# A change to a kernel

A Trainium2 kernel in Tile. Each change is traced through the code before it is run; then its result is given, and at the end why.

## The inputs

From the reference program:

~~~python
D_MODEL = 1024
BATCH = 1
SEQ = 1024
DEPTH = 1
D_RNN = D_MODEL
RG_HEADS = 4
RG_BLOCK = D_RNN // RG_HEADS
RG_C = 8.0
CONV4_WIDTH = 4
D_CONV = D_MODEL
CONV3_WIDTH = 3
D_FF = ((8 * D_MODEL + 3 * 256 - 1) // (3 * 256)) * 256
PLE_DIM = 256
EPS = 1e-6
IN_SPLITS = (D_RNN, D_RNN, D_CONV, D_CONV, D_CONV, D_MODEL, D_MODEL)
W_IN = sum(IN_SPLITS)
IN_OFFSETS = tuple(int(v) for v in np.cumsum(IN_SPLITS)[:-1])
kernel_name = "hybrid_rglru_shortconv_block"
_drawn_inputs = setup_inputs
def setup_inputs(seed: int = 0) -> dict:
    key = jax.random.key(seed)
    ks = jax.random.split(key, 20)
    def nrm(k, shape, fan_in):
        return jax.random.normal(k, shape, jnp.float32) * (fan_in ** -0.5)
    def gain(k, shape):
        return 1.0 + 0.05 * jax.random.normal(k, shape, jnp.float32)
    def bias(k, shape):
        return 0.02 * jax.random.normal(k, shape, jnp.float32)
    x = jax.random.normal(ks[0], (BATCH, SEQ, D_MODEL), jnp.float32)
    p = jax.random.normal(ks[1], (DEPTH, BATCH, SEQ, PLE_DIM), jnp.float32)
    g_mix = gain(ks[2], (DEPTH, D_MODEL))
    w_in = nrm(ks[3], (DEPTH, D_MODEL, W_IN), D_MODEL)
    conv4_w = nrm(ks[4], (DEPTH, CONV4_WIDTH, D_RNN), CONV4_WIDTH)
    conv4_b = bias(ks[5], (DEPTH, D_RNN))
    w_rg_r = nrm(ks[6], (DEPTH, RG_HEADS, RG_BLOCK, RG_BLOCK), RG_BLOCK)
    b_rg_r = bias(ks[7], (DEPTH, RG_HEADS, RG_BLOCK))
    w_rg_i = nrm(ks[8], (DEPTH, RG_HEADS, RG_BLOCK, RG_BLOCK), RG_BLOCK)
    b_rg_i = bias(ks[9], (DEPTH, RG_HEADS, RG_BLOCK))
    a_c = jax.random.uniform(ks[10], (DEPTH, D_RNN), jnp.float32, minval=0.9, maxval=0.999)
    a0 = a_c ** (1.0 / RG_C)
    lru_lambda = jnp.log(a0) - jnp.log1p(-a0)
    conv3_w = nrm(ks[11], (DEPTH, CONV3_WIDTH, D_CONV), CONV3_WIDTH)
    w_out = nrm(ks[12], (DEPTH, D_MODEL, D_MODEL), D_MODEL)
    g_ffn = gain(ks[13], (DEPTH, D_MODEL))
    w_gate_up = nrm(ks[14], (DEPTH, D_MODEL, 2 * D_FF), D_MODEL)
    w_down = nrm(ks[15], (DEPTH, D_FF, D_MODEL), D_FF)
    g_ple = gain(ks[16], (DEPTH, D_MODEL))
    w_ple_gate = nrm(ks[17], (DEPTH, D_MODEL, D_MODEL), D_MODEL)
    w_ple = nrm(ks[18], (DEPTH, PLE_DIM, D_MODEL), PLE_DIM)
    g_final = gain(ks[19], (D_MODEL,))
    return {"x": x, "p": p, "g_mix": g_mix, "w_in": w_in, "conv4_w": conv4_w,
            "conv4_b": conv4_b, "w_rg_r": w_rg_r, "b_rg_r": b_rg_r, "w_rg_i": w_rg_i,
            "b_rg_i": b_rg_i, "lru_lambda": lru_lambda, "conv3_w": conv3_w, "w_out": w_out,
            "g_ffn": g_ffn, "w_gate_up": w_gate_up, "w_down": w_down, "g_ple": g_ple,
            "w_ple_gate": w_ple_gate, "w_ple": w_ple, "g_final": g_final}
def setup_inputs(seed=0):
    import zlib
    import numpy as np
    out = dict(_drawn_inputs(seed))
    spreads = {}
    factors = {'b_rg_r': 62.554, 'b_rg_i': 38.711, 'g_ple': 7.587}
    for name, (base, spread) in spreads.items():
        noise = np.random.default_rng([zlib.crc32(name.encode()), seed]).standard_normal(out[name].shape)
        drawn = base * np.exp(spread * noise) if base else spread * noise
        out[name] = __import__('jax').numpy.asarray(drawn.astype(out[name].dtype))
    for name, factor in factors.items():
        out[name] = (out[name] * factor).astype(out[name].dtype)
    return out
~~~

## The kernel

This version passes the check below.

~~~python
from contextlib import ExitStack, nullcontext
import numpy as np
import concourse.bass as bass
import concourse.tile as tile
from concourse import mybir
from concourse.masks import make_identity
from concourse._compat import with_exitstack
F32 = mybir.dt.float32
F32R = mybir.dt.float32r
BF16 = mybir.dt.bfloat16
AF = mybir.ActivationFunctionType
ALU = mybir.AluOpType
P = 128
T = 1024
D = 1024
H = 512
DFF = 2816
NF = DFF // P
EPS = 1e-6
LEAD = 4
C_W4, C_B4, C_BR, C_BI, C_LAM, C_W3, C_GM, C_GF, C_GP, NCST = 0, 32, 40, 48, 56, 64, 88, 96, 104, 112
RX, RY, CB, CC, CX, GR, GC = range(7)
SECTION_ORDER = (RX, CC, CX, CB, GC, GR, RY)
PAIRS = [(h, s) for h in range(4) for s in SECTION_ORDER]
@with_exitstack
def kernel_body(ctx, tc, x, pT, w_in, w_gu, w_rg, w_out, w_down, w_pg, w_ple, cst, g_fin, out):
    nc = tc.nc
    def pool(st, name, bufs):
        return st.enter_context(tc.tile_pool(name=name, bufs=bufs, reuse_waits="tile"))
    cp = ctx.enter_context(tc.tile_pool(name="cp", bufs=1))
    ops = ctx.enter_context(tc.tile_pool(name="ops", bufs=7))
    sm = ctx.enter_context(tc.tile_pool(name="sm", bufs=2))
    pp = ctx.enter_context(tc.tile_pool(name="pp", bufs=8, space=bass.MemoryType.PSUM))
    m_d = tc.dram_tile([D, T], F32, name="m_d")
    act_d = tc.dram_tile([DFF, T], F32, name="act_d")
    x2_d = tc.dram_tile([T, D], F32, name="x2_d")
    x3_d = tc.dram_tile([T, D], F32, name="x3_d")
    pe_d = tc.dram_tile([T, D], F32, name="pe_d")
    def bank(name):
        return pp.tile([P, H], F32, tag="ps", name=name)
    def sooner(n):
        return tc.high_priority(offset=n) if n else nullcontext()
    ident = cp.tile([P, P], F32, name="ident")
    make_identity(nc, ident)
    cs = cp.tile([P, NCST], F32, name="cs")
    negc = cp.tile([P, 8], F32, name="negc")
    posc = cp.tile([P, 8], F32, name="posc")
    def col(c):
        return cs[:, c:c + 1]
    def split(hi, lo, src):
        nc.scalar.copy(hi, src)
        nc.vector.tensor_sub(lo, src, hi.bitcast(F32))
    def op_of(pieces, name):
        t = ops.tile([P, 2, 4, H], F32R, tag="op", name=name)
        k = 0
        for q in pieces:
            n = q.shape[1]
            split(t[:, 0, k:k + n], t[:, 1, k:k + n], q)
            k += n
        return t
    def each(fn, out, a, b):
        for o, i, j in zip(out, a, b):
            fn(o, i, j)
        return out
    add, sub = nc.vector.tensor_add, nc.vector.tensor_sub
    def halves(t, nk=4):
        return [t[:, 0:2], t[:, 2:nk]]
    def mm(ps, lhs, rhs, first, last, start):
        for n, (i, j) in enumerate(((1, 0), (0, 1), (0, 0))):
            nc.tensor.matmul(ps, lhs(i), rhs(j), start=start and first and n == 0,
                             stop=last and n == 2, skip_group_check=not start)
    def squares(ss, n, piece, jp):
        junk = jp.tile([P, D], BF16, tag="junk", name="junk", bufs=1)
        nc.scalar.activation(junk[:, :piece.shape[1]], piece, AF.Square, accum_out=ss[:, n:n + 1])
    def rstd(ss, nb):
        parts = ss.shape[1] // nb
        v = sm.tile([P, nb], F32, name="rv")
        if parts == 2:
            add(v, ss[:, 0:nb], ss[:, nb:2 * nb])
            ss = v
        nc.vector.tensor_scalar(out=v, in0=ss, scalar1=1.0 / D, scalar2=EPS, op0=ALU.mult, op1=ALU.add)
        s = sm.tile([P, nb], F32, name="rs")
        nc.scalar.sqrt(s, v)
        y = sm.tile([P, nb], F32, name="ry")
        nc.vector.reciprocal(y, s)
        t = sm.tile([P, nb], F32, name="rt")
        nc.vector.tensor_mul(t, y, y)
        nc.vector.tensor_mul(t, t, v)
        nc.vector.tensor_scalar(out=t, in0=t, scalar1=-0.5, scalar2=1.5, op0=ALU.mult, op1=ALU.add)
        z = sm.tile([P, nb], F32, name="rz")
        nc.vector.tensor_mul(z, y, t)
        return z
    def norm_half(xt, ss, gc, piece, spread):
        y = rstd(ss, 4)
        for b in range(4):
            if spread:
                nc.vector.tensor_scalar_mul(xt[b], xt[b], y[:, b:b + 1])
            else:
                nc.scalar.activation(xt[b], xt[b], AF.Copy, scale=y[:, b:b + 1])
        quarters = []
        for kh in range(2):
            q = [piece(), piece()]
            for k in range(4):
                kk = 4 * kh + k
                ps = bank("tp")
                for b in range(4):
                    nc.tensor.transpose(ps[:, b * P:(b + 1) * P], xt[b][:, kk * P:(kk + 1) * P], ident)
                dst = q[k // 2][:, k % 2]
                if spread and k % 2:
                    nc.vector.tensor_scalar_mul(dst, ps, col(gc + kk))
                else:
                    nc.scalar.activation(dst, ps, AF.Copy, scale=col(gc + kk))
            quarters.append(q)
        return quarters
    def right_operands(r11, r21, half1):
        o = [op_of(r11, "b11"), op_of(r21, "b21")]
        r12, r22 = half1()
        o.append(op_of(each(sub, r11, r12, r11), "t1"))
        o.append(op_of(each(sub, r11, r22, r11), "t2"))
        o.append(op_of(r22, "b22"))
        o.append(op_of(each(sub, r12, r22, r12), "t3"))
        o.append(op_of(each(sub, r21, r21, r11), "t4"))
        return o
    def stream(st, srcs, hops, take, pump=lambda: None, ahead=4, early=0):
        wp, wr, ev, ws, wq = st
        made = [0]
        n_pairs = len(srcs)
        seq = []
        for q in range(min(LEAD, n_pairs)):
            seq += [(q, 1), (q, 2)]
        for q in range(n_pairs):
            nxt = [(q + 1, i) for i in (1, 2)] if LEAD <= q + 1 < n_pairs else []
            main = [(q, 5), (q, 6), (q, 3), (q, 7)]
            if q and seq[-1] == (q - 1, 4) and q < LEAD:
                seq[-1:] = [main[0], (q - 1, 4)]
                main = main[1:]
            seq += main + nxt[:1] + [(q, 4)] + nxt[1:]
        raws, dma = {}, [None]
        def raw(q, blk):
            if (q, blk) not in raws:
                t = wr.tile([P, 8, P], F32, tag="wr", name="raw")
                dma[0] = nc.sync.dma_start(out=t, in_=srcs[q][blk])
                raws[q, blk] = t[:, 0:4], t[:, 4:8]
            return raws[q, blk]
        def tmp(fn, a, b, name):
            t = ws.tile([P, 4, P], F32, tag="ws", name=name)
            fn(t, a, b)
            return t
        sums = {}
        def left(q, i):
            if i == 1:
                s = raw(q, 0)[0]
            elif i == 2:
                s = raw(q, 0)[1]
                if q < LEAD:
                    del raws[q, 0]
            elif i == 5:
                (a11, a12), (a21, a22) = raw(q, 0), raw(q, 1)
                s = tmp(add, a21, a22, "s1")
                sums[q, 6] = tmp(sub, s, a11, "s2")
            elif i == 6:
                s = sums[q, 6]
                (a11, a12), (a21, a22) = raw(q, 0), raw(q, 1)
                sums[q, 3] = tmp(sub, a12, s, "s4")
            elif i == 3:
                s = sums[q, 3]
            elif i == 7:
                s = tmp(sub, raw(q, 0)[0], raw(q, 1)[0], "s3")
            else:
                s = raw(q, 1)[1]
            made[0] += 1
            t = (wq if made[0] % 7 == 0 else wp).tile([P, 2, 4, P], F32R, tag="wop", name="wop")
            split(t[:, 0], t[:, 1], s)
            return t
        def keep(ps, name):
            t = ev.tile([P, H], F32, tag="ev", name=name)
            with tc.high_priority(offset=400):
                nc.scalar.copy(t, ps)
            return t
        order = (1, 2, 5, 6, 3, 7, 4)
        queue = []
        for i in range(ahead):
            with tc.high_priority(offset=150):
                queue.append(left(*seq[i]))
        X, Y, s1, p5, u2 = {}, {}, {}, {}, {}
        for n, (q, i) in enumerate(seq):
            w = queue.pop(0)
            if n + ahead < len(seq):
                with sooner(150 if n + ahead < 2 * LEAD else 0):
                    queue.append(left(*seq[n + ahead]))
            if i == 1:
                ps = X[q] = bank("X")
            elif i == 2:
                ps = bank("Z")
            elif i == 5:
                ps = Y[q] = bank("Y")
            else:
                ps = (Y if i == 3 else X)[q]
            r = hops[order.index(i)]
            with sooner(150 if n < early else 0):
                for k in range(4):
                    mm(ps, lambda s: w[:, s, k, :], lambda s: r[:, s, k, :], k == 0, k == 3, i in (1, 2, 5))
            if i == 1:
                s1[q] = keep(ps, "s1")
            elif i == 2:
                take(q)(0, 0, ps, s1.pop(q))
            elif i == 5:
                p5[q] = keep(ps, "p5")
            elif i == 6:
                u2[q] = keep(ps, "u2")
            elif i == 3:
                take(q)(0, 1, ps, u2.pop(q))
            elif i == 7:
                take(q)(1, 1, ps, p5.pop(q))
            else:
                take(q)(1, 0, ps, None)
            pump()
        return dma[0].ins
    def outer(a, b, s1, nk, acc, after=lambda i: None, mid=lambda: None):
        def prep(i):
            if i == 1:
                return op_of(a[0, 0], "a11"), op_of(b[0, 0], "b11")
            if i == 2:
                return op_of(a[0, 1], "a12"), op_of(b[1, 0], "b21")
            if i == 5:
                each(add, s1, a[1, 0], a[1, 1])
                each(sub, b[0, 0], b[0, 1], b[0, 0])
                return op_of(s1, "s1"), op_of(b[0, 0], "t1")
            if i == 6:
                each(sub, a[1, 0], a[0, 0], a[1, 0])
                each(sub, a[0, 0], s1, a[0, 0])
                each(sub, b[0, 0], b[1, 1], b[0, 0])
                return op_of(a[0, 0], "s2"), op_of(b[0, 0], "t2")
            if i == 3:
                each(sub, a[0, 1], a[0, 1], a[0, 0])
                return op_of(a[0, 1], "s4"), op_of(b[1, 1], "b22")
            if i == 7:
                each(sub, b[0, 1], b[1, 1], b[0, 1])
                return op_of(a[1, 0], "s3"), op_of(b[0, 1], "t3")
            each(sub, b[1, 0], b[1, 0], b[0, 0])
            return op_of(a[1, 1], "a22"), op_of(b[1, 0], "t4")
        order = (1, 2, 5, 6, 3, 7, 4)
        gives = {1: (0, 0), 2: (0, 0), 5: (1, 1), 6: (0, 1), 3: (0, 1), 7: (1, 1), 4: (1, 0)}
        queue = [prep(1), prep(2)]
        X = [bank("X") for _ in range(4)]
        Y = None
        for n, i in enumerate(order):
            ao, bo = queue.pop(0)
            if 0 < n < 5:
                queue.append(prep(order[n + 2]))
            if i == 2:
                banks = [bank("Z") for _ in range(4)]
            elif i == 5:
                banks = Y = [bank("Y") for _ in range(4)]
            else:
                banks = Y if i == 3 else X
            for tb in range(4):
                for k in range(nk):
                    mm(banks[tb], lambda s: ao[:, s, k, tb * P:(tb + 1) * P], lambda s: bo[:, s, k, :],
                       k == 0, k == nk - 1, i in (1, 2, 5))
                with tc.high_priority(offset=100):
                    acc(gives[i][0] * 4 + tb, gives[i][1], banks[tb])
            after(i)
            if i == 1:
                mid()
                queue.append(prep(5))
    def load(pieces, src, r0, c0):
        for q in pieces:
            n = q.shape[1]
            nc.sync.dma_start(out=q, in_=src[r0:r0 + n * P, c0:c0 + H].rearrange("(k p) t -> p k t", p=P))
            r0 += n * P
    class Frame:
        def __init__(self, st, name, nq):
            self.pq = pool(st, name + "q", nq)
            self.pb = pool(st, name + "b", 4)
            self.pa = pool(st, name + "a", 4)
            self.pr = pool(st, name + "r", 4)
            self.pj = pool(st, name + "j", 1)
        def q(self, name, nk=4):
            return halves(self.pq.tile([P, 4, H], F32, tag="q", name=name), nk)
        def xs(self, name="xt"):
            return [(self.pa if b < 4 else self.pb).tile([P, D], F32, tag="x", name=name) for b in range(8)]
        def r(self):
            return self.pr.tile([P, 2, H], F32, tag="r", name="r")
        def r_late(self):
            return self.pa.tile([P, 2, H], F32, tag="x", name="r_late")
    def x_pieces():
        for half, dh in ((0, 0), (1, 1), (0, 1), (1, 0)):
            for b in range(4 * half, 4 * half + 4):
                yield b, dh
    def load_x(src, xt, part=None):
        for b, dh in x_pieces():
            nc.sync.dma_start(out=xt[b][:, dh * H:(dh + 1) * H], in_=src[b * P:(b + 1) * P, dh * H:(dh + 1) * H])
    def stats():
        return [sm.tile([P, 8], F32, name="ss") for _ in range(2)]
    def residual(xt, ss, fr, last, store):
        def acc(b, dh, ps):
            piece = xt[b][:, dh * H:(dh + 1) * H]
            add(piece, ps, piece)
        def after(i):
            if not last:
                return
            half, dh = {3: (0, 1), 7: (1, 1), 4: (1, 0)}.get(i, (None, None))
            if half is None:
                return
            if i == 3:
                for b in range(4):
                    squares(ss[0], b, xt[b][:, 0:H], fr.pj)
                    nc.sync.dma_start(out=store[b * P:(b + 1) * P, 0:H], in_=xt[b][:, 0:H])
            for b in range(4 * half, 4 * half + 4):
                piece = xt[b][:, dh * H:(dh + 1) * H]
                squares(ss[half], 4 * dh + b % 4, piece, fr.pj)
                nc.sync.dma_start(out=store[b * P:(b + 1) * P, dh * H:(dh + 1) * H], in_=piece)
        return acc, after
    def stream_pools(st):
        wr = pool(st, "wr", 4)
        wp, ev, ws = pool(st, "wp", 6), pool(st, "ev", 3), pool(st, "ws", 3)
        return wp, wr, ev, ws, pool(st, "wq", 1)
    with ExitStack() as st:
        fr = Frame(st, "p0", 5)
        warm = sm.tile([P, 1], F32, name="warm", bufs=1)
        nc.vector.memset(warm, 1.0)
        nc.scalar.sqrt(warm, warm)
        prow, wple = fr.q("prow"), fr.q("wple")
        pl, wl = (ops.tile([P, 2, 4, H], F32R, tag="op", name=n) for n in ("o_p", "o_wple"))
        for h in range(2):
            for t, o, src in ((prow, pl, pT), (wple, wl, w_ple)):
                nc.sync.dma_start(out=t[h], in_=src[:, h * H:(h + 1) * H].rearrange("(k p) t -> p k t", p=P))
                split(o[:, 0, 2 * h:2 * h + 2], o[:, 1, 2 * h:2 * h + 2], t[h])
        xt = fr.xs()
        for b in range(8):
            nc.sync.dma_start(out=xt[b], in_=x[b * P:(b + 1) * P, :])
            if b == 0:
                nc.sync.dma_start(out=cs, in_=cst)
        ss = stats()
        def ple(dh):
            for tb in range(8):
                ps = bank("ple")
                c = (tb % 4) * P
                for k in range(2):
                    mm(ps, lambda s: pl[:, s, 2 * (tb // 4) + k, c:c + P], lambda s: wl[:, s, 2 * dh + k, :],
                       k == 0, k == 1, True)
                t = fr.pj.tile([P, H], F32, tag="peo", name="peo", bufs=2)
                nc.scalar.copy(t, ps)
                nc.sync.dma_start(out=pe_d[tb * P:(tb + 1) * P, dh * H:(dh + 1) * H], in_=t)
        ple(0)
        for b in range(4):
            squares(ss[0], b, xt[b], fr.pj)
        r11, r21 = norm_half(xt[0:4], ss[0][:, 0:4], C_GM, fr.r, True)
        ple(1)
        def half1():
            for b in range(4):
                squares(ss[1], b, xt[4 + b], fr.pj)
            return norm_half(xt[4:8], ss[1][:, 0:4], C_GM, fr.r_late, True)
        hops = right_operands(r11, r21, half1)
    with ExitStack() as st:
        sp = stream_pools(st)
        wp, wr = sp[:2]
        zp = pool(st, "zp", 12)
        tp = pool(st, "tp", 6)
        store = {}
        def ztile(name):
            return zp.tile([P, H + 4], F32, tag="z", name=name)
        def ttile(name):
            return tp.tile([P, H], F32, tag="t", name=name)
        def gathered(dst, psum, sb):
            with tc.high_priority(offset=400):
                if sb is None:
                    nc.scalar.copy(dst, psum)
                else:
                    add(dst, psum, sb)
        def halo(sec, h, blk, width):
            a, b = store[sec, h, blk, 0], store[sec, h, blk, 1]
            nc.vector.memset(a[:, 4 - width:4], 0.0)
            nc.vector.tensor_copy(b[:, 4 - width:4], a[:, H + 4 - width:H + 4])
        def both(sec, h, blk):
            return (sec, h, blk, 0) in store and (sec, h, blk, 1) in store
        def recurrence(h):
            prev = [None, None]
            for half in range(2):
                xc = []
                for blk in range(2):
                    c = 2 * h + blk
                    xr = store.pop((RX, h, blk, half))
                    t = ttile("xc")
                    nc.scalar.activation(t, xr[:, 4:H + 4], AF.Identity, scale=col(C_W4 + 24 + c), bias=col(C_B4 + c))
                    for k in (2, 1, 0):
                        nc.vector.scalar_tensor_tensor(out=t, in0=xr[:, k + 1:k + 1 + H], scalar=col(C_W4 + 8 * k + c),
                                                       in1=t, op0=ALU.mult, op1=ALU.add)
                    xc.append(t)
                    yield
                xo = []
                for blk in range(2):
                    t = wp.tile([P, 2, H], F32R, tag="wop", name="xo")
                    split(t[:, 0], t[:, 1], xc[blk])
                    xo.append(t)
                raw = wr.tile([P, 2, 2, 256], F32, tag="wr", name="rg_raw")
                nc.sync.dma_start(out=raw, in_=w_rg[h])
                gates = {}
                for g, b in ((0, C_BR), (1, C_BI)):
                    rw = wp.tile([P, 2, 2, 256], F32R, tag="wop", name="rg_w")
                    split(rw[:, 0], rw[:, 1], raw[:, g])
                    for blk in range(2):
                        ps = bank("rg")
                        for it in range(2):
                            mm(ps, lambda s: rw[:, s, it, blk * P:(blk + 1) * P], lambda s: xo[it][:, s],
                               it == 0, it == 1, True)
                        t = ttile("gate")
                        nc.scalar.activation(t, ps, AF.Sigmoid, bias=col(b + 2 * h + blk))
                        gates[blk, g] = t
                    yield
                for blk in range(2):
                    nc.vector.tensor_mul(xc[blk], xc[blk], gates[blk, 1])
                yield
                a = []
                for blk in range(2):
                    c = 2 * h + blk
                    r = gates[blk, 0]
                    t = ttile("a")
                    nc.scalar.activation(t, r, AF.Exp, scale=negc[:, c:c + 1])
                    nc.scalar.activation(r, r, AF.Tanh, scale=posc[:, c:c + 1])
                    a.append(t)
                for blk in range(2):
                    t = bank("m2")
                    r = gates[blk, 0]
                    nc.scalar.activation(t, a[blk], AF.Square)
                    nc.vector.scalar_tensor_tensor(out=r, in0=t, scalar=1.0, in1=r, op0=ALU.add, op1=ALU.mult)
                yield
                for blk in range(2):
                    nc.scalar.sqrt(gates[blk, 0], gates[blk, 0])
                for blk in range(2):
                    nc.vector.tensor_mul(xc[blk], xc[blk], gates[blk, 0])
                    hs = ztile("hs")[:, 0:H]
                    nc.vector.tensor_tensor_scan(out=hs, data0=a[blk], data1=xc[blk],
                                                 initial=0.0 if half == 0 else prev[blk][:, H - 1:H],
                                                 op0=ALU.mult, op1=ALU.add)
                    prev[blk] = hs
                    store["h", h, blk, half] = hs
                yield
        lam = cs[:, C_LAM:C_LAM + 8]
        def tiny(name):
            return sm.tile([P, 8], F32, name=name, bufs=1)
        neg, e, s, q, w = tiny("neg"), tiny("e"), tiny("s"), tiny("q"), tiny("w")
        nc.vector.tensor_scalar_mul(neg, lam, -1.0)
        nc.vector.tensor_tensor(out=w, in0=neg, in1=lam, op=ALU.max)
        nc.scalar.activation(e, w, AF.Exp, scale=-1.0)
        nc.vector.tensor_scalar_add(q, e, 2.0)
        nc.vector.reciprocal(q, q)
        nc.vector.tensor_mul(s, e, q)
        nc.vector.tensor_mul(q, s, s)
        nc.vector.memset(w, 1.0 / 19)
        for n in (17, 15, 13, 11, 9, 7, 5, 3, 1):
            nc.vector.tensor_mul(w, w, q)
            nc.vector.tensor_scalar_add(w, w, 1.0 / n)
        nc.vector.tensor_mul(w, w, s)
        nc.vector.tensor_scalar_mul(w, w, 2.0)
        nc.vector.tensor_scalar_max(neg, neg, 0.0)
        nc.vector.tensor_add(w, w, neg)
        nc.vector.tensor_scalar_mul(posc, w, 8.0)
        nc.vector.tensor_scalar_mul(negc, w, -8.0)
        work = []
        count = [0]
        def pump():
            count[0] += 1
            if count[0] % 2 == 0 and work and next(work[0], False) is False:
                work.pop(0)
        def need(key):
            while key not in store:
                next(work[0])
            return store[key]
        def gate_v(h, blk, half):
            key = h, blk, half
            if ("v", *key) not in store:
                return
            v = store["v", *key]
            for sec in (CB, GC):
                if (sec, *key) in store:
                    nc.vector.tensor_mul(v, v, store.pop((sec, *key)))
        def taker(h, sec):
            def take(blk, half, psum, sb):
                key = (h, blk, half)
                if sec in (RX, CC):
                    t = store[sec, *key] = ztile("z")
                    gathered(t[:, 4:H + 4], psum, sb)
                    if sec == RX and both(RX, h, blk):
                        halo(RX, h, blk, 3)
                        if both(RX, h, 1 - blk):
                            work.append(recurrence(h))
                    return
                t = ztile("z")[:, 0:H]
                fn = {RY: AF.Gelu_apprx_tanh, GR: AF.Sigmoid, GC: AF.Sigmoid}.get(sec)
                if fn is not None and sb is None:
                    nc.scalar.activation(t, psum, fn)
                else:
                    gathered(t, psum, sb)
                    if fn is not None:
                        nc.scalar.activation(t, t, fn)
                if sec == CX:
                    c = store.pop((CC, *key))
                    nc.vector.tensor_mul(c[:, 4:H + 4], c[:, 4:H + 4], t)
                    store[CX, *key] = c
                    if both(CX, h, blk):
                        halo(CX, h, blk, 2)
                        cc = 2 * h + blk
                        for hf in range(2):
                            s = store.pop((CX, h, blk, hf))
                            v = ztile("v")[:, 0:H]
                            nc.scalar.activation(v, s[:, 4:H + 4], AF.Copy, scale=col(C_W3 + 16 + cc))
                            for k in (1, 0):
                                nc.vector.scalar_tensor_tensor(out=v, in0=s[:, k + 2:k + 2 + H],
                                                               scalar=col(C_W3 + 8 * k + cc), in1=v,
                                                               op0=ALU.mult, op1=ALU.add)
                            store["v", h, blk, hf] = v
                            gate_v(h, blk, hf)
                elif sec in (CB, GC):
                    store[sec, *key] = t
                    gate_v(*key)
                elif sec == GR:
                    hs = need(("h", *key))
                    g = store["g", *key] = t
                    nc.vector.tensor_mul(g, g, hs)
                else:
                    v = store.pop(("v", *key))
                    nc.vector.tensor_mul(t, t, store.pop(("g", *key)))
                    add(v, v, t)
                    r0 = (2 * h + blk) * P
                    nc.sync.dma_start(out=m_d[r0:r0 + P, half * H:(half + 1) * H], in_=v)
            return take
        loaded = stream(sp, [w_in[s * 4 + h] for h, s in PAIRS], hops, lambda n: taker(*PAIRS[n]), pump=pump, early=1)
    def raw_pair(name):
        t = ops.tile([P, 2, 4, H], F32, tag="op", name=name)
        return t
    with ExitStack() as st:
        fr = Frame(st, "p2", 5)
        r1 = raw_pair("a11b11")
        a = {(0, 0): halves(r1[:, 0])}
        b = {(0, 0): halves(r1[:, 1])}
        with tc.issue_after(loaded):
            load(a[0, 0], m_d, 0, 0)
            load(b[0, 0], w_out, 0, 0)
        a[0, 1], b[1, 0] = fr.q("a12"), fr.q("b21")
        load(a[0, 1], m_d, H, 0)
        load(b[1, 0], w_out, H, 0)
        xt = fr.xs()
        bc = raw_pair("bc")
        b[0, 1], b[1, 1] = halves(bc[:, 0]), halves(bc[:, 1])
        with tc.issue_after(loaded):
            load(b[0, 1], w_out, 0, H)
        a[1, 0], a[1, 1] = fr.q("a21"), fr.q("a22")
        load(a[1, 0], m_d, 0, H)
        load(a[1, 1], m_d, H, H)
        load_x(x, xt)
        load(b[1, 1], w_out, H, H)
        ss = stats()
        acc, after = residual(xt, ss, fr, True, x2_d)
        q_r = []
        def after2(i):
            after(i)
            if i == 3:
                q_r.extend(norm_half(xt[0:4], ss[0], C_GF, fr.r, False))
        outer(a, b, fr.q("s1"), 4, acc, after2)
        hops = right_operands(*q_r, lambda: norm_half(xt[4:8], ss[1], C_GF, fr.r_late, True))
    with ExitStack() as st:
        sp = stream_pools(st)
        ap = pool(st, "ap", 10)
        held = {}
        def swiglu(f):
            def take(blk, half, psum, sb):
                t = psum
                if sb is not None:
                    t = ap.tile([P, H], F32, tag="a", name="a")
                    with tc.high_priority(offset=400):
                        add(t, psum, sb)
                if blk == 0:
                    nc.scalar.activation(t, t, AF.Silu)
                    held[f, half] = t
                else:
                    r = held.pop((f, half))
                    nc.vector.tensor_mul(r, t, r)
                    nc.sync.dma_start(out=act_d[f * P:(f + 1) * P, half * H:(half + 1) * H], in_=r)
            return take
        loaded = stream(sp, [w_gu[f] for f in range(NF)], hops, swiglu, early=3)
    with ExitStack() as st:
        fr = Frame(st, "p4", 5)
        chunks = ((0, 3), (6, 4), (14, 4))
        r1 = raw_pair("a11b11")
        qs = [fr.q(n) for n in ("a12", "b21", "a21", "a22", "s1")]
        bc = raw_pair("bc")
        xt = fr.xs()
        ss = stats()
        q_r = []
        for n, (f0, nk) in enumerate(chunks):
            k = [[q[0], q[1][:, 0:nk - 2]] for q in qs]
            a = {(0, 0): halves(r1[:, 0], nk), (0, 1): k[0], (1, 0): k[2], (1, 1): k[3]}
            b = {(0, 0): halves(r1[:, 1], nk), (1, 0): k[1], (0, 1): halves(bc[:, 0], nk), (1, 1): halves(bc[:, 1], nk)}
            r0, rh = f0 * P, nk * P
            with tc.issue_after(loaded):
                load(a[0, 0], act_d, r0, 0)
                load(b[0, 0], w_down, r0, 0)
            load(a[0, 1], act_d, r0 + rh, 0)
            load(b[1, 0], w_down, r0 + rh, 0)
            with tc.issue_after(loaded):
                load(b[0, 1], w_down, r0, H)
            load(a[1, 0], act_d, r0, H)
            load(a[1, 1], act_d, r0 + rh, H)
            if n == 0:
                load_x(x2_d, xt)
            load(b[1, 1], w_down, r0 + rh, H)
            acc, after = residual(xt, ss, fr, n == 2, x3_d)
            def after4(i):
                after(i)
                if n == 2 and i == 3:
                    q_r.extend(norm_half(xt[0:4], ss[0], C_GP, fr.r, False))
            outer(a, b, k[4], nk, acc, after4)
        raws = {(j, dh): fr.q("b") for dh in range(2) for j in range(2)}
        right = {}
        for dh in range(2):
            for j in range(2):
                load(raws[j, dh], w_pg, j * H, dh * H)
        def op_b(dh):
            for j in range(2):
                right[j, dh] = op_of(raws[j, dh], "b")
        def op_in_x(pieces, name):
            t = [[fr.pa.tile([P, 2, H], F32R, tag="x", name=name) for _ in range(2)] for _ in range(2)]
            for n, q in enumerate(pieces):
                split(t[0][n], t[1][n], q)
            return lambda s, k: t[s][k // 2][:, k % 2]
        def op_a(quarters):
            o = [op_of(quarters[0], "a")]
            return [lambda s, k: o[0][:, s, k], op_in_x(quarters[1], "a")]
        gf = fr.pj.tile([P, D], F32, tag="gf", name="gf")
        nc.sync.dma_start(out=gf, in_=g_fin)
        fin, fss = {}, {}
        def gate(b, dh, left):
            ps = bank("pg")
            c = (b % 4) * P
            for n, (i, j) in enumerate(((1, 0), (0, 1), (0, 0))):
                for k in range(8):
                    nc.tensor.matmul(ps, left[k // 4](i, k % 4)[:, c:c + P], right[k // 4, dh][:, j, k % 4, :],
                                     start=n + k == 0, stop=n == 2 and k == 7)
            if b not in fin:
                t = fin[b] = fr.pq.tile([P, 2, D], F32, tag="q", name="fin")
                nc.sync.dma_start(out=t[:, 0], in_=x3_d[b * P:(b + 1) * P, :])
                nc.sync.dma_start(out=t[:, 1], in_=pe_d[b * P:(b + 1) * P, :])
                fss[b] = sm.tile([P, 2], F32, name="fss", bufs=4)
            cols = slice(dh * H, (dh + 1) * H)
            xr, pr = fin[b][:, 0, cols], fin[b][:, 1, cols]
            nc.scalar.activation(ps, ps, AF.Sigmoid)
            nc.vector.tensor_mul(pr, ps, pr)
            add(xr, xr, pr)
            squares(fss[b], dh, xr, fr.pj)
            if dh == 0:
                return
            y = rstd(fss[b], 1)
            xr = fin[b][:, 0]
            nc.vector.scalar_tensor_tensor(out=xr, in0=xr, scalar=y, in1=gf, op0=ALU.mult, op1=ALU.mult)
            nc.sync.dma_start(out=out[b * P:(b + 1) * P, :], in_=xr)
        left0 = op_a(q_r)
        op_b(0)
        for b in range(2):
            gate(b, 0, left0)
        op_b(1)
        late = [p for n in ("r12", "r22") for p in fr.q(n)]
        q_late = norm_half(xt[4:8], ss[1], C_GP, lambda: late.pop(0), True)
        for b in range(2, 4):
            gate(b, 0, left0)
        left1 = [op_of(q_late[0], "a"), op_of(q_late[1], "a")]
        left1 = [lambda s, k, o=o: o[:, s, k] for o in left1]
        for b in range(4):
            gate(b, 1, left0)
        for b in range(4, 8):
            for dh in range(2):
                gate(b, dh, left1)
def _columns(a):
    a = np.asarray(a).reshape(-1, 8, P)
    return a.transpose(2, 0, 1).reshape(P, -1)
def _pair_rows(w):
    n = w.shape[1]
    return np.ascontiguousarray(w.reshape(8, P, n, 2, P).transpose(2, 3, 1, 0, 4))
def _arrays(x, p, g_mix, w_in, conv4_w, conv4_b, w_rg_r, b_rg_r, w_rg_i, b_rg_i, lru_lambda, conv3_w, w_out,
            g_ffn, w_gate_up, w_down, g_ple, w_ple_gate, w_ple, g_final):
    c = np.ascontiguousarray
    n = lambda a: np.asarray(a)
    gu = n(w_gate_up)[0].reshape(D, 2, NF, P).transpose(0, 2, 1, 3)
    rg = np.stack([n(w_rg_r)[0], n(w_rg_i)[0]])
    return {
        "x": c(n(x)[0]),
        "pT": c(n(p)[0, 0].T),
        "w_in": _pair_rows(n(w_in)[0].reshape(D, 28, 2, P)),
        "w_gu": _pair_rows(gu),
        "w_rg": c(rg.reshape(2, 4, 2, P, 256).transpose(1, 3, 0, 2, 4)),
        "w_out": c(n(w_out)[0]),
        "w_down": c(n(w_down)[0]),
        "w_pg": c(n(w_ple_gate)[0]),
        "w_ple": c(n(w_ple)[0]),
        "cst": c(np.concatenate([_columns(n(a)[0]) for a in (conv4_w, conv4_b, b_rg_r, b_rg_i, lru_lambda, conv3_w,
                                                              g_mix, g_ffn, g_ple)], axis=1)),
        "g_fin": c(np.broadcast_to(n(g_final), (P, D))),
    }
def build(nc, arrays):
    args = [nc.dram_tensor(f"in_{k}", a.shape, mybir.dt.from_np(a.dtype), kind="ExternalInput").ap()
            for k, a in arrays.items()]
    out = nc.dram_tensor("out_0", (T, D), F32, kind="ExternalOutput").ap()
    with tile.TileContext(nc) as tc:
        kernel_body(tc, *args, out)
def kernel(**inputs):
    import concourse.bacc as bacc
    from concourse.bass_utils import run_bass_kernel_spmd as run
    arrays = _arrays(**inputs)
    nc = bacc.Bacc("TRN2", target_bir_lowering=False, num_devices=1)
    build(nc, arrays)
    r = run(nc, [{f"in_{k}": a for k, a in arrays.items()}], core_ids=[0])
    return r.results[0]["out_0"].reshape(1, T, D)
~~~

## The check

Each version is built for the chip and then run in the instruction-level simulator with its race detector on. The run must end, and the outputs must be finite and agree with the reference within bounds. A version can fail by a data race, a semaphore race, a deadlock, NaN or inf, wrong values, a read of memory that it has not written, or a refusal by the build. The simulator fills memory that was never written with NaN and refuses most reads of bytes that still belong to an earlier tile. Tile gives a tile its slot at its first write; tiles of one tag take their slots in the order in which the code first writes them, while other ready work may be reordered; a deadlock over slots is found when the kernel is built.

## Change 1, to the kernel above

~~~diff
--- before.py
+++ after.py
@@ -124,6 +124,7 @@
     def stream(st, srcs, hops, take, pump=lambda: None, ahead=4, early=0):
         wp, wr, ev, ws, wq = st
         made = [0]
+        made_of = [0, 0, 0]
         n_pairs = len(srcs)
         seq = []
         for q in range(min(LEAD, n_pairs)):
@@ -147,7 +148,7 @@
             fn(t, a, b)
             return t
         sums = {}
-        def left(q, i):
+        def source(q, i):
             if i == 1:
                 s = raw(q, 0)[0]
             elif i == 2:
@@ -168,26 +169,36 @@
                 s = tmp(sub, raw(q, 0)[0], raw(q, 1)[0], "s3")
             else:
                 s = raw(q, 1)[1]
+            return (s,)
+        def high(s):
             made[0] += 1
             t = (wq if made[0] % 7 == 0 else wp).tile([P, 2, 4, P], F32R, tag="wop", name="wop")
-            split(t[:, 0], t[:, 1], s)
+            nc.scalar.copy(t[:, 0], s)
+            return t, s
+        def low(t, s):
+            sub(t[:, 1], s, t[:, 0].bitcast(F32))
             return t
+        steps = [(source, ahead + 2), (high, ahead + 1), (low, ahead)]
+        ready = [list(seq), [], [], []]
+        def advance(n):
+            for j, (fn, lead) in enumerate(steps):
+                k = made_of[j]
+                while k < min(n + lead, len(seq)):
+                    with sooner(150 if k < 2 * LEAD else 0):
+                        ready[j + 1].append(fn(*ready[j][k]))
+                    k += 1
+                made_of[j] = k
         def keep(ps, name):
             t = ev.tile([P, H], F32, tag="ev", name=name)
             with tc.high_priority(offset=400):
                 nc.scalar.copy(t, ps)
             return t
         order = (1, 2, 5, 6, 3, 7, 4)
-        queue = []
-        for i in range(ahead):
-            with tc.high_priority(offset=150):
-                queue.append(left(*seq[i]))
+        advance(0)
         X, Y, s1, p5, u2 = {}, {}, {}, {}, {}
         for n, (q, i) in enumerate(seq):
-            w = queue.pop(0)
-            if n + ahead < len(seq):
-                with sooner(150 if n + ahead < 2 * LEAD else 0):
-                    queue.append(left(*seq[n + ahead]))
+            w = ready[3][n]
+            advance(n + 1)
             if i == 1:
                 ps = X[q] = bank("X")
             elif i == 2:
~~~

### Trace

1. Hunks in order.
- `made_of = [0, 0, 0]` is a Python counter list in `stream`.
- `left` becomes `source`. It still takes `wr` (4 slots, tag "wr") and `ws` (3 slots, tag "ws") tiles, and returns `(s,)`.
- `high` takes a "wop" tile (`wp` 6 slots, `wq` 1) and writes plane 0. `low` writes plane 1.
- `steps`, `ready` and `advance` run the stages with leads 6, 5 and 4.
- The old queue is removed: `advance(0)` fills, and `w = ready[3][n]; advance(n + 1)` feeds the loop.

2. Indices. `advance(0)` makes sources 0..5, highs 0..4, lows 0..3. In trip n, `advance(n + 1)` reaches source n+6, high n+5, low n+4. `ready[0]` holds (q, i) pairs, `ready[1]` one-tuples, `ready[2]` pairs (t, s), `ready[3]` tiles, so every `fn(*...)` has the right arity. Trip 0 reads `ready[3][0]`, already made. On the last trip `min(n + lead, len(seq))` stops all stages, and every low exists by then. No index runs out.

3. Values. `high` copies s into plane 0 on ScalarE, and `low` subtracts plane 0 bitcast to F32 on VectorE, as `split` does. Operands are SBUF fp32. Does anything change s between the two? `tmp` writes a fresh tile, and each reload after `del raws[q, 0]` takes a new raw tile. The later reads are recorded on the tile, so its release follows `low`. The s kept in `ready` is the same tile object throughout; the bytes agree.

4. `wr`, 4 slots. At source 8, the reloaded (0,0) and (0,1) need the slots of the first (0,0) and (1,0). Their readers are lows 0..3, and lows through 5 are already written. At 12, (1,0) and (1,1) need the early (2,0) and (3,0); lows through 9 are written. At 17, (2,0) and (2,1) need the second (0,0), last read by source 11, and (0,1), last read by low 13; lows through 14 are written. In the steady part (q,0) ends at source (q,7) and (q,1) at low (q,4), so three are live.

5. `rg_raw` also takes a `wr` slot. At n=17 sources through 23 are written, so slots hold (2,0), (2,1), (3,0), (3,1). Source 21 is (2,7), the last reader of (2,0), and is written already. At n=61, (8,0) ends at source 61, also written. The next raw, (10,0) at source 69, uses (8,1), free after low 63. No cycle through this tag.

6. `ws`, 3 slots. In the early order 8:(0,5), 9:(0,6), 10:(0,3), 11:(0,7), 12:(1,5). Source 8 takes s1 and s2, source 9 s4, source 11 s3 in s1's slot after low 8. Source 12 needs two: s2's slot is free after low 9, but s4's waits for low 10, written just after source 12 in the same `advance`. Does that lock? Low 10 is not a first write; its wop tile got its slot at high 10, whose own slot came from the matmul of item 3. It needs nothing from source 12, so as ready work it may go first. The same shape recurs at 17 and 22. From q=4 on, seven items separate the 5s and the lows precede.

7. "wop", without the recurrence: in trip n live tiles are n..n+5, six, against 6+1 slots. Item k uses `wq` when k+1 is a multiple of 7, so items k and k+7 share a slot; item k-7 was consumed long before. This covers the second stream.

8. "wop" with the recurrence. Its first append is at n=13 and steps run on odd n: xo, xo and rw at n=17, the second rw at 19. After trip 17 items 18..22 are live; 20 is in `wq`, so `wp` holds four, xo takes two, and rw waits for matmul 18, (1,4), which uses the existing X bank. At 19, items 21..24 plus two xo fill six; rw waits for matmuls 20 and 21, (2,3) and (2,7), also in existing banks. This resolves.

9. Head 1 appends at n=56, with gates at 61 and 63. After 63, items 64..68 and two xo exceed six, so high 68 waits for matmul 64, (9,2), and rw for 65, (9,5). Both want new PSUM banks, and the "rg" banks stand before them in code order. Is that a cycle? If first writes of "ps" are held strictly in code order, it is.

10. The constant to compare is the lead of 4 before the change. There, after trip 63, items 64..67, none in `wq`, plus two xo also fill six. The second rw waits for matmul 64, (9,2), wanting a new Z bank after the "rg" banks. The same cycle would exist, yet that version builds and ends. So rg matmuls whose operands are not yet there did not keep a later ready matmul from a bank in that case. The change deepens the wait by one item: matmul 65 must also overtake. Matmul 65's tile has high and low 65 already written, and Y takes one more of 8 banks. The older case does not prove the deeper one, so some risk stays.

11. Engine order. Each `low` follows its `high` by a tracked dependency across ScalarE and VectorE, with the semaphore generated. The matmul of n reads both planes, written by tracked instructions. The removed queue held only Python order; no wait went with it. `sooner` alters priority only.

12. Weighing. Data, indices, `wr` and `ws` all close. The riskiest access is the second `rw` of heads 1 and 3 in `wp`, with high 68 before it; it closes if matmuls 64 and 65 may take banks ahead of the blocked rg matmuls, which the smaller case at lead 4 supports. The likelier forecast is a pass, with a slot deadlock at build as the alternative.

Verdict before the run: it passes the check (chance of passing: 60 in 100).

### Result

The version deadlocked.

~~~text
DeadlockException: Deadlock detected!
Tile raw_2252 (needed by I-2253, InstDMACopy from kernel.py::143) is waiting for a slot of tag 'wr' of pool 'wr' (bufs=4); all of that tag's slots are held by raw_1949, raw_2062, raw_2141, rg_raw_2019.
Tile rg_w_2081 (needed by I-2082, InstTensorCopy from kernel.py::51) is waiting for a slot of tag 'wop' of pool 'wp' (bufs=6); all of that tag's slots are held by wop_1955, wop_1979, wop_2044, wop_2064, xo_2013, xo_2016.
Tile s3_2224 (needed by I-2225, InstTensorTensor from kernel.py::148) is waiting for a slot of tag 'ws' of pool 'ws' (bufs=3); all of that tag's slots are held by s1_2143, s2_2145, s4_2164.
If the tiles on a line above must be live at the same time, raise bufs= for their tag or give some of them another tag.
  line 722, in kernel: build(nc, arrays)
  line 715, in build: with tile.TileContext(nc) as tc:
~~~

## Trying a fix

Step 9 found it: at head 1's n=63 the second rw, rg_w_2081, lacks a wp slot behind xo_2013, xo_2016 and wop_1955, 1979, 2044, 2064, likely items 64, 65, 67, 68. `high` leading by `ahead + 1` added 68. raw_2252 and s3_2224 queue behind. Shift all leads down one.

~~~diff
--- before.py
+++ after.py
@@ -179,5 +179,5 @@
             sub(t[:, 1], s, t[:, 0].bitcast(F32))
             return t
-        steps = [(source, ahead + 2), (high, ahead + 1), (low, ahead)]
+        steps = [(source, ahead + 1), (high, ahead), (low, ahead - 1)]
         ready = [list(seq), [], [], []]
         def advance(n):
~~~

High 68 now follows the second rw, so two xo and at most four wop tiles precede it; with matmul 66 done, five of six wp slots are held, as in the passing kernel. Matmul 66 can run since it accumulates into an existing X bank. The stages keep their mutual distances, so the raw and ws orders stay those already traced, with fewer tiles in flight. Remaining risk is source still leading by five, one more than originally, against rg_raw in later heads. A pass is likelier. Chance of passing: 85 in 100.

The patched version passed the check.

The run confirms that the slot deadlock is gone; nothing ran on a chip. The patch cures the fault and keeps the three stages, but gives up the extra item of `high` lead and leaves `low` leading by three. "the raw and ws orders stay those already traced" is false for raws: at n=31 lead 6 wrote source 37, (5,5), with raw (5,1), before head 0's second `rg_raw`; now it comes after. No other place needs mending.

## Why change 1 failed

The rule that decides is the check's own: tiles of one tag are first written in code order. Items 64 and 65 open new banks after the two `bank("rg")` tiles, whose matmuls need the second `rw`. Items 67 and 68 depend on Y, the latter through the `u2` copy queued behind `p5`. Before the change, `high` came with lead 4, so item 68 was written after that `rw`.

On a chip. The build stops while the instructions are being ordered, so no program exists and nothing reaches a chip.

The trace in hindsight. Step 9 found the cycle; step 10 talked it away. Because the version with lead 4 passed, step 10 concluded that blocked rg matmuls did not keep a later matmul from a bank. That was assumed unchecked.

At lead 4 the holders are items 64 to 67 and two xo. Item 66 is (9,6), and `ps = (Y if i == 3 else X)[q]` gives it the X bank opened in trip 62, before the rg banks. It can overtake, and its tile goes to `rw`. No bank order is broken, so the order rule is consistent with both runs, and with the patched version, which restores that one free slot. Trying each holder for the bank it needs would have shown the slot. So step 10's "The second rw waits for matmul 64" and "The same cycle would exist" are false: that `rw` waits only for matmul 66.

Step 9's "high 68 waits for matmul 64" is false: wop_1955, item 64, is still held while item 68 already has its tile. Step 8's claim that `rw` at trip 19 waits for matmul 20 is wrong too, since item 20 is in `wq` and frees no slot of `wp`.

To carry over. When a change makes operand tiles earlier in a pool shared with a side computation, list every holder at the tightest point and ask which can finish without a new tile that stands, in its tag's order, behind a tile the blocked work must write first. If the passing code survives there, find the holder that frees its slot before concluding that the order rule does not bind.
